# A change to a kernel

A Trainium2 kernel in raw Bass. Each change is traced through the code before it is run; then its result is given, and at the end why.

## The inputs

From the reference program:

~~~python
D_MODEL = 1024
BATCH = 1
SEQ = 1024
DEPTH = 1
MIX_WIDTH = D_MODEL
GLA_WIDTH = MIX_WIDTH // 2
POOL_WIDTH = MIX_WIDTH - GLA_WIDTH
GLA_HEADS = 4
GLA_DV = GLA_WIDTH // GLA_HEADS
GLA_DK = GLA_DV // 2
GLA_KEY_WIDTH = GLA_HEADS * GLA_DK
GLA_GATE_RANK = 16
GLA_TAU = 16.0
GLA_CHUNK = 64
POOL_WINDOWS = (2, 4, 8, 16)
POOL_GROUPS = len(POOL_WINDOWS)
POOL_GROUP_WIDTH = POOL_WIDTH // POOL_GROUPS
PEER_HEADS = 8
PEER_NKEYS = 128
PEER_EXPERTS = PEER_NKEYS * PEER_NKEYS
PEER_QDIM = 256
PEER_HALF = PEER_QDIM // 2
PEER_TOPK = 16
PEER_TOKEN_BLOCK = 128
N_MOD = 6
EPS = 1e-6
IN_SIZES = (GLA_KEY_WIDTH, GLA_KEY_WIDTH, GLA_WIDTH, GLA_WIDTH, GLA_GATE_RANK, GLA_GATE_RANK, POOL_WIDTH)
IN_COLS = sum(IN_SIZES)
IN_SPLITS = tuple(int(s) for s in np.cumsum(IN_SIZES)[:-1])
kernel_name = "hybrid_gla_pool_peer_encoder_layer"
_drawn_inputs = setup_inputs
def setup_inputs(seed: int = 0) -> dict:
    key = jax.random.key(seed)
    ks = jax.random.split(key, 24)
    L, D = DEPTH, D_MODEL
    f32 = jnp.float32
    def nrm(k, shape, scale):
        return jax.random.normal(k, shape, f32) * scale
    def gain(k, shape):
        return 1.0 + 0.01 * jax.random.normal(k, shape, f32)
    return {
        "x": jax.random.normal(ks[0], (BATCH, SEQ, D), f32),
        "c": jax.random.normal(ks[1], (BATCH, D), f32),
        "w_mod": nrm(ks[2], (L, D, N_MOD * D), 0.5 * D ** -0.5),
        "b_mod": nrm(ks[3], (L, N_MOD * D), 0.01),
        "g_pre_mix": gain(ks[4], (L, D)),
        "g_post_mix": gain(ks[5], (L, D)),
        "w_in": nrm(ks[6], (L, D, IN_COLS), D ** -0.5),
        "w_alpha_f": nrm(ks[7], (L, GLA_GATE_RANK, GLA_KEY_WIDTH), GLA_GATE_RANK ** -0.5),
        "b_alpha_f": nrm(ks[8], (L, GLA_KEY_WIDTH), 0.01),
        "w_alpha_b": nrm(ks[9], (L, GLA_GATE_RANK, GLA_KEY_WIDTH), GLA_GATE_RANK ** -0.5),
        "b_alpha_b": nrm(ks[10], (L, GLA_KEY_WIDTH), 0.01),
        "g_gla_head": gain(ks[11], (L, GLA_WIDTH)),
        "w_pool": nrm(ks[12], (L, POOL_GROUPS, POOL_GROUP_WIDTH, POOL_GROUP_WIDTH), POOL_GROUP_WIDTH ** -0.5),
        "pool_scale": gain(ks[13], (L, POOL_WIDTH)),
        "w_out": nrm(ks[14], (L, MIX_WIDTH, D), MIX_WIDTH ** -0.5),
        "g_pre_ffn": gain(ks[15], (L, D)),
        "g_post_ffn": gain(ks[16], (L, D)),
        "w_peer_q": nrm(ks[17], (L, D, PEER_HEADS * PEER_QDIM), D ** -0.5),
        "peer_sub_keys": nrm(ks[18], (L, PEER_HEADS, 2, PEER_NKEYS, PEER_HALF), PEER_HALF ** -0.5),
        "peer_u": nrm(ks[19], (L, PEER_EXPERTS, D), D ** -0.5),
        "peer_v": nrm(ks[20], (L, PEER_EXPERTS, D), PEER_HEADS ** -0.5),
    }
def setup_inputs(seed=0):
    import zlib
    import numpy as np
    out = dict(_drawn_inputs(seed))
    spreads = {}
    factors = {'g_pre_mix': 2.835,
     'g_post_mix': 3.119,
     'b_alpha_f': 7.443,
     'b_alpha_b': 6.528,
     'g_gla_head': 4.303,
     'pool_scale': 3.539,
     'g_post_ffn': 8.0}
    for name, (base, spread) in spreads.items():
        noise = np.random.default_rng([zlib.crc32(name.encode()), seed]).standard_normal(out[name].shape)
        drawn = base * np.exp(spread * noise) if base else spread * noise
        out[name] = jnp.asarray(drawn.astype(out[name].dtype))
    for name, factor in factors.items():
        out[name] = (out[name] * factor).astype(out[name].dtype)
    return out
~~~

## The kernel

This version passes the check below. Parts that the changes do not touch are left out, as marked.

~~~python
from contextlib import ExitStack
import numpy as np
import concourse.bass as bass
from concourse import mybir
F32 = mybir.dt.float32
F32R = mybir.dt.float32r
U32 = mybir.dt.uint32
ALU = mybir.AluOpType
ACT = mybir.ActivationFunctionType
AX = mybir.AxisListType.X
P = 128
D = 1024
S = 1024
# ... lines 14 to 18 left out
GLA_HEADS, GLA_DK, GLA_DV = 4, 64, 128
PAIRS = GLA_HEADS // 2
CHUNK = 64
NCHUNK = S // CHUNK
TAU = 16.0
# ... lines 24 to 26 left out
HEADS, NKEYS, TOPK = 8, 128, 16
QTILES = 2 * HEADS
# ... lines 29 to 100 left out
def modulate_transposed(g, tag, xn, hf, tp, scale, shift, sems, act, dve, pe):
# ... lines 102 to 109 left out
    if act is not None:
        for k in range(KC):
# ... lines 112 to 114 left out
            act.activation(hf[k % 2][:], tp[k % 2][:], ACT.Identity, bias=shift[:, k:k + 1],
                           scale=scale[:, k:k + 1]).then_inc(s_hf, 1)
# ... lines 117 to 122 left out
def mod_column(g, dve, col, w):
    return dve.scalar_tensor_tensor(w, w, 1.0, g.silu_row[:], ALU.mult, ALU.mult, accum_out=g.mod[:, bass.ds(col, 1)])
def modulation(g):
# ... lines 126 to 144 left out
    with nc.psum_tensor("tp_a0", [P, S], F32) as tp0, nc.psum_tensor("tp_a1", [P, S], F32) as tp1, nc.Block() as block:
# ... lines 146 to 160 left out
        def _(act):
# ... lines 162 to 170 left out
            act.activation(g.rstd[:, 0:TT], g.ssq[:, 0:TT], ACT.Sqrt, scale=1.0 / D, bias=g.eps[:]).then_inc(root_ready, 1)
# ... lines 172 to 177 left out
        def _(dve):
# ... lines 179 to 182 left out
            for t in range(TT):
                last = dve.tensor_scalar(x[:, t, :], x[:, t, :], g.rstd[:, t:t + 1], None, ALU.mult)
# ... lines 185 to 193 left out
            dve.scalar_tensor_tensor(g.scale1[:], g.mod[:, KC:2 * KC], 1.0, g.vec("g_pre_mix"), ALU.add, ALU.mult)\
# ... lines 195 to 207 left out
def projections(g):
# ... lines 209 to 235 left out
    with nc.psum_tensor("acc_b0", [P, S], F32) as acc0, nc.psum_tensor("acc_b1", [P, S], F32) as acc1, \
# ... lines 237 to 258 left out
        def _(act):
# ... lines 260 to 279 left out
            def pool_group_out(n):
                act.wait_ge(pool_mm, n + 1)
                act.activation(g.z[:, 8 + n, :], acc[0][:], ACT.Copy, scale=g.vec("pool_scale")[:, n:n + 1])\
# ... lines 283 to 290 left out
        def _(dve):
# ... lines 292 to 313 left out
            dve.scalar_tensor_tensor(g.scale2[:], g.mod[:, 4 * KC:5 * KC], 1.0, g.vec("g_pre_ffn"), ALU.add, ALU.mult)
            dve.tensor_tensor(g.gate_cols[:, 0:KC], g.mod[:, 2 * KC:3 * KC], g.vec("g_post_mix"), ALU.mult)
            dve.tensor_tensor(g.gate_cols[:, KC:], g.mod[:, 5 * KC:6 * KC], g.vec("g_post_ffn"), ALU.mult)
# ... lines 317 to 323 left out
            def pool_group(n, w):
# ... lines 325 to 338 left out
                dve.scalar_tensor_tensor(pooled[:], body, 1.0 / w, p, ALU.mult, ALU.subtract)
                for e in range(2):
                    cols = slice(0, PAD) if e == 0 else slice(S - PAD, S)
                    dve.tensor_tensor(edge_tmp[:, e * PAD:(e + 1) * PAD], src[:, PAD + cols.start:PAD + cols.stop],
                                      edges[:, n, e * PAD:(e + 1) * PAD], ALU.mult)
# ... lines 344 to 384 left out
                    tile_product(pe, acc[s], w_hi[s], w_lo[s], g.a_hi, g.a_lo).then_inc(tile_done, 1)
            pe.wait_ge(lo_ready, QKRP + 1)
            tile_product(pe, acc[0], w_hi[0], w_lo[0], g.a_hi, g.a_lo).then_inc(tile_done, 1)
            pe.wait_ge(lo_ready, QKRP + 1 + VP)
            pe.wait_ge(tile_out, QKRP)
            for t in range(TT):
                if t >= 2:
                    pe.wait_ge(v_out, t - 1)
                if t in POOL_AT:
                    pool_product(POOL_AT[t])
                if t in ROWS_AT:
                    make_rows(ROWS_AT[t])
                dst = acc[1][:, (t % 2) * HALF:(t % 2 + 1) * HALF]
                for k in range(KC):
                    ah, al = g.a_hi[:, k, t * P:(t + 1) * P], g.a_lo[:, k, t * P:(t + 1) * P]
                    pe.matmul(dst, ah, wv_hi[:, k, :], start=k == 0, stop=False)
                    pe.matmul(dst, ah, wv_lo[:, k, :], start=False, stop=False)
                    last = pe.matmul(dst, al, wv_hi[:, k, :], start=False, stop=k == KC - 1)
                last.then_inc(v_done, 1)
            pool_product(3)
            make_rows(3)
def decays(g):
    nc, i, sem = g.nc, g.i, g.sem
    reset = g.at("reset", 68, [P, S])
    la = g.at("la", 72, [P, PAIRS, S])
    prefix = g.at("prefix", 80, [P, PAIRS, S])
    tail = g.at("tail", 88, [P, PAIRS, S])
    e_q = g.at("e_q", 96, [P, PAIRS, S])
    e_inv = g.at("e_inv", 104, [P, PAIRS, S])
    e_end = g.at("e_end", 112, [P, PAIRS, S])
    g.q_dec = [g.at(f"q_dec{d}", (187, 144)[d], [P, PAIRS, S]) for d in range(2)]
    g.k_inv = [g.at(f"k_inv{d}", 128 + 24 * d, [P, PAIRS, S]) for d in range(2)]
    g.k_end = [g.at(f"k_end{d}", 136 + 24 * d, [P, PAIRS, S]) for d in range(2)]
    g.gamma = g.at("gamma", 168, [P, 2, PAIRS, NCHUNK])
    soft = [g.at(f"softplus{n}", 169 + 8 * n, [P, PAIRS, S]) for n in range(2)]
    w_alpha = g.at("w_alpha", 185, [P, GLA_HEADS * GLA_DK])
    consts_in, weights_in = sem("reset_in"), sem("small_w_in")
    logits, logit_out, ln_ready, scan_ready, tail_ready, exps_ready, k_end_done = (sem(n) for n in (
        "logits", "logit_out", "ln_ready", "scan_ready", "tail_ready", "exps_ready", "k_end_done"))
    with ExitStack() as banks:
        lps = [banks.enter_context(nc.psum_tensor(f"logit{n}", [P, S], F32)) for n in range(PAIRS)]
        block = banks.enter_context(nc.Block())
        flat = lambda a: a[:].rearrange("p a b -> p (a b)")
        chunks = lambda a, pair: a[:, pair, :].rearrange("p (n c) -> p n c", c=CHUNK)
        last_of = lambda a, pair: chunks(a, pair)[:, :, CHUNK - 1:CHUNK]
        @block.sync
        def _(sp):
            sp.dma_start(w_alpha[:], i["w_alpha"]).then_inc(weights_in, 16)
            sp.dma_start(reset[:], i["reset"]).then_inc(consts_in, 16)
        @block.tensor
        def _(pe):
            pe.wait_ge(weights_in, 16)
            for d in range(2):
                if d:
                    pe.wait_ge(logit_out, 1)
                rows = slice(64 * d, 64 * d + RANK)
                for pair in range(PAIRS):
                    for half in range(2):
                        cols = slice(half * HALF, (half + 1) * HALF)
                        last = pe.matmul(lps[pair][:, cols], w_alpha[rows, pair * P:(pair + 1) * P], g.za[rows, cols],
                                         start=True, stop=True)
                last.then_inc(logits, 1)
        @block.scalar
        def _(act):
            def softplus(d):
                act.wait_ge(logit_out, d + 1)
                if d:
                    act.wait_ge(scan_ready, d)
                act.activation(flat(soft[0]), flat(la), ACT.Abs)
                act.drain()
                act.activation(flat(soft[0]), flat(soft[0]), ACT.Exp, scale=-1.0)
                act.drain()
                act.activation(flat(soft[1]), flat(soft[0]), ACT.Ln, bias=1.0).then_inc(ln_ready, 1)
            softplus(0)
            for d in range(2):
                act.wait_ge(scan_ready, d + 1)
                for pair in range(PAIRS):
                    act.activation(g.gamma[:, d, pair, :], last_of(prefix, pair).squeeze(2), ACT.Exp, scale=1.0 / TAU)
                act.wait_ge(tail_ready, d + 1)
                b = prefix if d == 0 else e_end
# ... lines 465 to 479 stand in the diff
                bias = g.vec("b_alpha_f" if d == 0 else "b_alpha_b")
                dve.wait_ge(logits, d + 1)
                for pair in range(PAIRS):
                    last = dve.tensor_scalar(la[:, pair, :], lps[pair][:], bias[:, pair:pair + 1], None, ALU.add)
                last.then_inc(logit_out, 1)
            logit(0)
            dve.wait_ge(consts_in, 16)
            for d in range(2):
                dve.wait_ge(logit_out, d + 1)
                dve.wait_ge(ln_ready, d + 1)
                dve.scalar_tensor_tensor(flat(la), flat(la), 0.0, flat(soft[1]), ALU.min, ALU.subtract)
                dve.drain()
                for pair in range(PAIRS):
                    last = dve.tensor_tensor_scan(prefix[:, pair, :], reset[:], la[:, pair, :], 0.0, ALU.mult, ALU.add)
                last.then_inc(scan_ready, 1)
                dve.drain()
                for pair in range(PAIRS):
                    total = last_of(prefix, pair).to_broadcast([P, NCHUNK, CHUNK])
                    if d == 0:
                        last = dve.tensor_tensor(chunks(tail, pair), total, chunks(prefix, pair), ALU.subtract)
                    else:
                        dve.tensor_tensor(tail[:, pair, :], prefix[:, pair, :], la[:, pair, :], ALU.subtract)
                        dve.wait_ge(k_end_done, 1)
                        dve.drain()
                        last = dve.tensor_tensor(chunks(e_end, pair), total, chunks(tail, pair), ALU.subtract)
                last.then_inc(tail_ready, 1)
                if d == 0:
                    logit(1)
                q, k = g.z[:, 0:2, :].rearrange("p a b -> p (a b)"), g.z[:, 2:4, :].rearrange("p a b -> p (a b)")
                dve.wait_ge(exps_ready, 3 * d + 1)
                dve.scalar_tensor_tensor(flat(g.q_dec[d]), q, GLA_DK ** -0.5, flat(e_q), ALU.mult, ALU.mult)
# ... lines 511 to 516 stand in the diff
    k_tok = [g.at(f"k_tok{d}", 68 + 8 * d, [P, TT, PAIRS * P]) for d in range(2)]
    state = g.at("state", 84, [P, 2, PAIRS, NCHUNK, GLA_DV])
    scores = [g.at(f"scores{n}", 169 + 0.5 * n, [P, P]) for n in range(4)]
    kt_ps, kt_out, upd_ps, upd_done, sc_ps, sc_out, o_ps_done, o_out = (sem(n) for n in (
        "kt_ps", "kt_out", "upd_ps", "upd_done", "sc_ps", "sc_out", "o_done", "o_out"))
    o_ssq, o_root, o_rstd = sem("o_ssq"), sem("o_root"), sem("o_rstd")
    junk = g.at("junk_o", 172, [P, GLA_DV])
    g.wo_raw = [g.at(f"wo_raw{s}", kb, [P, D]) for s, kb in enumerate((48, 116, 120, 124))]
    g.wo_in = [sem(f"wo_in{s}") for s in range(WO_RING)]
    steps = NCHUNK - 1
    with ExitStack() as banks:
        bank = lambda name: banks.enter_context(nc.psum_tensor(name, [P, 4, P], F32))
        tr = [bank(f"tr{n}") for n in range(2)]
        upd = [[bank(f"upd{d}{n}") for n in range(2)] for d in range(2)]
        ops = upd
        sps = [bank(f"sps{n}") for n in range(2)]
        block = banks.enter_context(nc.Block())
        groups = [(d, pair, q) for d in range(2) for pair in range(PAIRS) for q in range(TT // 4)]
        chunk_at = lambda d, n: n if d == 0 else NCHUNK - 1 - n
        @block.sync
        def _(sp):
            for n in range(WO_RING):
                sp.dma_start(g.wo_raw[n][:], i["w_out"][:, MIX_ORDER[n], :]).then_inc(g.wo_in[n], 16)
        @block.tensor
        def _(pe):
            for n, (d, pair, q) in enumerate(groups):
                if n >= 2:
                    pe.wait_ge(kt_out, n - 1)
                for t in range(4):
                    cols = slice((4 * q + t) * P, (4 * q + t + 1) * P)
                    last = pe.transpose(tr[n % 2][:, t, :], g.k_end[d][:, pair, cols], g.ident)
                last.then_inc(kt_ps, 1)
            pe.wait_ge(kt_out, len(groups))
            for n in range(steps):
                if n >= 2:
                    pe.wait_ge(upd_done, n - 1)
                for d in range(2):
                    c = chunk_at(d, n)
                    rows = slice(CHUNK * (c % 2), CHUNK * (c % 2) + CHUNK)
                    for pair in range(PAIRS):
                        for h in range(2):
                            head = 2 * pair + h
                            last = pe.matmul(upd[d][n % 2][h * GLA_DK:(h + 1) * GLA_DK, pair, :],
                                             k_tok[d][rows, c // 2, pair * P + h * GLA_DK:pair * P + (h + 1) * GLA_DK],
                                             g.v[rows, c // 2, head * GLA_DV:(head + 1) * GLA_DV], start=True, stop=True)
                last.then_inc(upd_ps, 1)
            def score(n):
                t, head = n // GLA_HEADS, n % GLA_HEADS
                pair, keys = head // 2, slice(GLA_DK * (head % 2), GLA_DK * (head % 2 + 1))
                cols = slice(t * P, (t + 1) * P)
                if n >= 2:
                    pe.wait_ge(sc_out, n - 1)
                for d in range(2):
                    last = pe.matmul(sps[n % 2][:, d, :], g.k_inv[d][keys, pair, cols], g.q_dec[d][keys, pair, cols],
                                     start=True, stop=True)
                last.then_inc(sc_ps, 1)
            score(0)
            for n in range(TT * GLA_HEADS):
                t, head = n // GLA_HEADS, n % GLA_HEADS
                pair, keys = head // 2, slice(GLA_DK * (head % 2), GLA_DK * (head % 2 + 1))
                if n + 1 < TT * GLA_HEADS:
                    score(n + 1)
                pe.wait_ge(sc_out, n + 1)
                if head == 0 and t >= 2:
                    pe.wait_ge(o_out, t - 1)
                if n == 0:
                    pe.wait_ge(upd_done, steps)
                cols = slice(head * GLA_DV, (head + 1) * GLA_DV)
                dst = ops[t % 2][head % 2][:, pair, :]
                pe.matmul(dst, scores[n % 4][:], g.v[:, t, cols], start=True, stop=False)
                for half in range(2):
                    c = 2 * t + half
                    rows = slice(CHUNK * half, CHUNK * (half + 1))
                    for d in range(2):
                        last = pe.matmul(dst[rows, :], g.q_dec[d][keys, pair, c * CHUNK:(c + 1) * CHUNK],
                                         state[keys, d, pair, c, :], start=False, stop=d == 1)
                if head == GLA_HEADS - 1:
                    last.then_inc(o_ps_done, 1)
        @block.vector
        def _(dve):
# ... lines 597 to 604 left out
            for n in range(steps):
                dve.wait_ge(upd_ps, n + 1)
                for d in range(2):
                    c, nxt = chunk_at(d, n), chunk_at(d, n + 1)
                    for pair in range(PAIRS):
                        last = dve.scalar_tensor_tensor(state[:, d, pair, nxt, :], state[:, d, pair, c, :],
                                                        g.gamma[:, d, pair, c:c + 1], upd[d][n % 2][:, pair, :],
                                                        ALU.mult, ALU.add)
# ... lines 613 to 627 left out
        def _(act):
            for t in range(TT):
# ... lines 630 to 638 left out
                act.activation(g.rstd[:, cols], g.ssq[:, cols], ACT.Sqrt, scale=1.0 / GLA_DV, bias=g.eps[:]).then_inc(o_root, 1)
                act.wait_ge(o_rstd, t + 1)
                for head in range(GLA_HEADS):
                    n = t * GLA_HEADS + head
                    last = act.activation(g.o[:, t, head * GLA_DV:(head + 1) * GLA_DV], ops[t % 2][head % 2][:, head // 2, :],
                                          ACT.Copy, scale=g.rstd[:, n:n + 1])
# ... lines 645 to 647 left out
def mix_out(g):
# ... lines 649 to 667 left out
    with ExitStack() as banks:
# ... lines 669 to 671 left out
        flat = lambda a: a[:].rearrange("p a b -> p (a b)")
# ... lines 673 to 701 left out
        def _(act):
# ... lines 703 to 708 left out
            def modulate(t):
# ... lines 710 to 712 left out
                for k in range(KC):
                    last = act.activation(hf[t % 2][:, k, :], otp[t % 2][:, k, :], ACT.Identity,
                                          bias=g.mod[:, 3 * KC + k:3 * KC + k + 1], scale=g.scale2[:, k:k + 1])
# ... lines 716 to 718 left out
            for t in range(TT):
# ... lines 720 to 722 left out
                act.activation(g.rstd[:, 2 * t:2 * t + 1], g.ssq[:, 2 * t:2 * t + 1], ACT.Sqrt, scale=1.0 / D,
# ... lines 724 to 727 left out
                act.activation(g.rstd[:, 2 * t + 1:2 * t + 2], g.ssq[:, 2 * t + 1:2 * t + 2], ACT.Sqrt, scale=1.0 / D,
# ... lines 729 to 735 left out
        def _(dve):
            for k in range(GLA_HEADS):
                dve.wait_ge(ot_ps, k + 1)
                dve.scalar_tensor_tensor(mf[k][:], flat(otp[k % 2]), g.vec("g_gla_head")[:, k:k + 1], g.z[:, 4 + k, :],
                                         ALU.mult, ALU.mult).then_inc(mf_ready, 1)
# ... lines 741 to 750 left out
            for t in range(TT):
# ... lines 752 to 754 left out
                dve.scalar_tensor_tensor(junk_v[:], mps[t % 2][:], g.rstd[:, 2 * t:2 * t + 1], g.gate_rows[:, 0, :],
                                         ALU.mult, ALU.mult)
# ... lines 757 to 764 left out
                dve.tensor_scalar(xn[t % 2][:], xt[t % 2][:], g.rstd[:, 2 * t + 1:2 * t + 2], None, ALU.mult)\
# ... lines 766 to 846 left out
def topk_head(g, dve, h, topk_done):
    flat = lambda a: a.rearrange("p a b -> p (a b)")
# ... lines 849 to 863 left out
    cand, rest = flat(g.cand[:]), flat(g.cand_rest[:])
# ... lines 865 to 881 left out
    dve.tensor_tensor(g.match[:], g.match[:], g.idx[:].unsqueeze(2).to_broadcast(full), ALU.mult)
# ... lines 883 to 885 left out
def finish_topk(g, dve, n, shifted, exps, slots_ready):
# ... lines 887 to 894 left out
    dve.tensor_tensor(g.gates[:], g.gates[:], g.norm[:].unsqueeze(2).to_broadcast([P, HEADS, TOPK]), ALU.mult)\
       .then_inc(slots_ready, 1)
def retrieval_scores(g):
# ... lines 898 to 900 left out
    keys = g.at("keys", 8, [P, QTILES, NKEYS])
# ... lines 902 to 915 left out
    with ExitStack() as banks:
# ... lines 917 to 920 left out
        def _(sp):
            sp.dma_start(keys[:], i["keys"]).then_inc(keys_in, 16)
# ... lines 923 to 977 left out
        def _(pe):
# ... lines 979 to 981 left out
            def score(n, s):
                pe.wait_ge(q_out, n + 1)
                for t in range(TT):
                    last = pe.matmul(sps[s][:, t, :], q[s][:, t * P:(t + 1) * P], keys[:, bass.ds(n, 1), :],
# ... lines 986 to 1019 left out
def expert_sweep_1(g):
# ... lines 1021 to 1038 left out
    with ExitStack() as banks:
# ... lines 1040 to 1094 left out
        def _(pool):
            def step(j, h, half, b, topk, more, switch, opening=False):
                for u in range(2):
                    pool.wait_ge(eq_ready, 2 * b + u + 1)
                    for part in (1, 0):
                        gate = g.slots[:, 2 + part, bass.ds(h * TOK + u * TOK // 2, TOK // 2)]
                        last = pool.tensor_tensor(onehot_2[u][:, :, part, :], onehot_2[u][:, :, 0, :].bitcast(F32),
                                                  gate.unsqueeze(2).to_broadcast([P, TOK // 2, NKEYS]), ALU.mult)
# ... lines 1103 to 1105 left out
        def _(act):
# ... lines 1107 to 1110 left out
            act.activation(g.gates[:], g.gates[:], ACT.Exp).then_inc(g.exps, 1)
            def step(j, h, half, b, topk, more, switch, opening=False):
                for s in range(2):
# ... lines 1114 to 1122 left out
                    if switch and s == 0:
                        act.wait_ge(g.shifted, j + 2)
                        act.activation(g.gates[:], g.gates[:], ACT.Exp).then_inc(g.exps, 1)
# ... lines 1126 to 1179 left out
        def _(pe):
            flat = lambda a: a.rearrange("p a b -> p (a b)")
            def transpose_slots():
                for n, src in enumerate((flat(g.chosen[:, 0]), flat(g.chosen[:, 1]), flat(g.gates[:]))):
# ... lines 1184 to 1205 left out
def expert_sweep_2(g):
# ... lines 1207 to 1222 left out
    with ExitStack() as banks:
# ... lines 1224 to 1258 left out
        def _(act):
# ... lines 1260 to 1266 left out
            def finish(r, t):
# ... lines 1268 to 1276 left out
                act.activation(g.rstd[:, n:n + 1], g.ssq[:, n:n + 1], ACT.Sqrt, scale=1.0 / D, bias=g.eps[:]).then_inc(y_root, 1)
# ... lines 1278 to 1290 left out
        def _(dve):
            def prepare(m, s, turn, gate_turn):
# ... lines 1293 to 1296 left out
                dve.tensor_tensor(cf[s % 2][:].rearrange("p (j t) -> p j t", t=GTOK), gates,
                                  at[s % RING][:].rearrange("p (j t) -> p j t", t=GTOK), ALU.mult).then_inc(cf_r, 1)
# ... lines 1299 to 1302 left out
            def finish(r, t):
# ... lines 1304 to 1307 left out
                dve.scalar_tensor_tensor(y[:, t, :], y[:, t, :], g.rstd[:, n:n + 1], g.gate_rows[:, 1, :],
                                         ALU.mult, ALU.mult).then_inc(y_scaled, 1)
# ... lines 1310 to 1350 left out
def lay_out(a):
# ... lines 1352 to 1370 left out
    return {
# ... lines 1372 to 1385 left out
        "keys": f(one["peer_sub_keys"].reshape(QTILES, NKEYS, P).transpose(2, 0, 1)),
# ... lines 1387 to 1399 left out
~~~

## The check

Each version is built for the chip and then run in the instruction-level simulator with its race detector on. The run must end, and the outputs must be finite and agree with the reference within bounds. A version can fail by a data race, a semaphore race, a deadlock, NaN or inf, wrong values, a read of memory that it has not written, or a refusal by the build. The simulator fills memory that was never written with NaN and refuses most reads of bytes that still belong to an earlier tile.

## Change 1, to the kernel above

~~~diff
--- before.py
+++ after.py
@@ -465,15 +465,14 @@
                 act.activation(flat(e_q), flat(b), ACT.Exp, scale=1.0 / TAU).then_inc(exps_ready, 1)
                 act.activation(flat(e_inv), flat(b), ACT.Exp, scale=-1.0 / TAU).then_inc(exps_ready, 1)
                 act.drain()
-                act.activation(flat(e_end), flat(tail), ACT.Exp, scale=1.0 / TAU).then_inc(exps_ready, 1)
                 if d == 0:
                     softplus(1)
+                act.activation(flat(e_end), flat(tail), ACT.Exp, scale=1.0 / TAU).then_inc(exps_ready, 1)
         @block.gpsimd
         def _(pool):
-            for d in range(2):
-                k = g.z[:, 2:4, :].rearrange("p a b -> p (a b)")
-                pool.wait_ge(exps_ready, 3 * d + 3)
-                pool.tensor_tensor(flat(g.k_end[d]), k, flat(e_end), ALU.mult).then_inc(k_end_done, 1)
+            pool.wait_ge(exps_ready, 3)
+            keys = g.z[:, 2:4, :].rearrange("p a b -> p (a b)")
+            pool.tensor_tensor(flat(g.k_end[0]), keys, flat(e_end), ALU.mult).then_inc(k_end_done, 1)
         @block.vector
         def _(dve):
             def logit(d):
@@ -511,6 +510,8 @@
                 dve.wait_ge(exps_ready, 3 * d + 2)
                 dve.tensor_tensor(flat(g.k_inv[d]), k, flat(e_inv), ALU.mult)
                 dve.drain()
+            dve.wait_ge(exps_ready, 6)
+            dve.tensor_tensor(flat(g.k_end[1]), k, flat(e_end), ALU.mult)
 def attention(g):
     nc, i, sem = g.nc, g.i, g.sem
     g.o = g.at("o", 0, [P, TT, GLA_HEADS * GLA_DV])
~~~

### Trace

1. Diff by hunk.
 - Scalar queue in `decays`: the `e_end` Exp, which reads `tail` and carries the third `exps_ready` increment of each trip, moves below `softplus(1)` for d=0.
 - Gpsimd queue: the loop over d goes. One product writes `g.k_end[0]` after `exps_ready` 3 and raises `k_end_done` to 1.
 - Vector queue: after the loop, a wait for `exps_ready` 6 and a product into `g.k_end[1]` from `k` and `e_end`.

2. Does the move deadlock ScalarE? `softplus(1)` waits for `logit_out` 2 and `scan_ready` 1. VectorE at d=0 raises `scan_ready` to 1, then `tail_ready` to 1, then runs `logit(1)`, which waits only for `logits` 2. TensorE gives that after `logit_out` 1. VectorE reaches its `exps_ready` waits after `logit(1)`, so nothing here needs the moved Exp. At d=1, VectorE waits for `k_end_done` 1, which needs `exps_ready` 3. That comes from the moved Exp, which follows `softplus(1)`, already satisfiable. No cycle.

3. Semaphore values. ScalarE raises `exps_ready` to 1 (`e_q`), 2 (`e_inv`), 3 (`e_end`), then 4, 5, 6 at d=1. All come from one queue in that order, and VectorE waits for 1, 2, 4, 5, 6 while Gpsimd waits for 3. `k_end_done` now ends at 1, and the only printed wait on it is for 1. These counts agree.

4. The new VectorE product: is `k` defined, and are the bytes ready? `k` is set in each loop trip from `g.z[:, 2:4, :]`. `e_end` at d=1 is written by ScalarE and signalled by increment 6. The output `k_end1` is at 160 to 168 KiB, and `softplus0` starts at 169, with `gamma` at 168, so no printed buffer of `decays` shares it. Two fp32 SBUF inputs on VectorE are legal, and a drain precedes it. This access closes.

5. `e_end` between trips: VectorE at d=1 writes `chunks(e_end, pair)` after `dve.wait_ge(k_end_done, 1)`. That follows Gpsimd's read, which follows increment 3, which is the moved Exp's completion. Both the Exp's write and the Gpsimd read are ordered before it.

6. `prefix` and `soft`: the d=1 scan overwrites `prefix`, read by `e_q` and `e_inv` at d=0. VectorE waited for `exps_ready` 2 in trip 0, so it is ordered. `soft[1]` is rewritten by `softplus(1)` only after `scan_ready` 1, past VectorE's read of it. Both close.

7. `tail`: what orders the d=0 Exp's read of it before VectorE's d=1 overwrite? At d=1, pair 0, VectorE runs `dve.tensor_tensor(tail[:, pair, :], prefix[:, pair, :], la[:, pair, :], ALU.subtract)` before `dve.wait_ge(k_end_done, 1)`. Its waits up to there are `exps_ready` 1 and 2, `logit_out` 2 and `ln_ready` 2.
 Formerly `ln_ready` 2 came from an Ln behind the `e_end` Exp, with `act.drain()` between, so it covered the read. Now the Exp that reads `flat(tail)` is issued after that Ln. `ln_ready` 2 says nothing about it, and `exps_ready` 2 comes from `e_inv`, earlier still.

8. Could anything else order the two? The drains on VectorE concern its own queue. The Trainium skill's architecture overview states that engines run in parallel and synchronize only through semaphores. After the Ln's increment, VectorE runs a `scalar_tensor_tensor`, two scans and drains, while ScalarE runs the Exp over 2048 elements. In time the read may well finish first, but no wait makes it so. Pair 1's `tail` write comes after `k_end_done` 1 and is ordered; pair 0's [P, 1024] half is not.

9. Weighing: the queues make progress, counts match, and the new operands are legal and written. The unordered pair is ScalarE's d=0 read of `tail[:, 0, :]` against VectorE's d=1 write of it, present on every schedule as a missing order. Values would probably come out right in simulated time, so a race report is the expected first failure.

Verdict before the run: it fails with a data race (chance of passing: 7 in 100).

### Result

The version failed with a data race.

~~~text
RaceCondition: Single-core race (core 0)
WRITE(tail_1067) without proper synchronization with prior op READ(tail_1067) which is Activation instruction #72, but this WRITE is only synchronized with Activation instructions through #71.
Prior Instruction I-1120 : ACT Activation out=[dt.float32@e_end_1070_set:[[2048, 128], [1, 2048]]] in=[dt.float32@tail_1067_set:[[2048, 128], [1, 2048]], 0, 0.0625, 0] func=ActivationFunctionType.Exp  update:S[exps_ready]++1
Current Instruction I-1163 : DVE TensorTensor out=[dt.float32@tail_1067_set:[[2048, 128], [1, 1024]]] in=[dt.float32@prefix_1066_set:[[2048, 128], [1, 1024]], dt.float32@la_1065_set:[[2048, 128], [1, 1024]]] op=AluOpType.subtract 
~~~

## Trying a fix

Step 7 found this fault: the message's READ is the d=0 `e_end` Exp, I-1120 (Activation #72), and I-1163 is VectorE's pair 0 write of `tail_1067`, synchronized only through #71. The repair tried here supplies a VectorE wait for that Exp, `exps_ready` 3, before the write.

~~~diff
--- before.py
+++ after.py
@@ -498,4 +498,5 @@
                         last = dve.tensor_tensor(chunks(tail, pair), total, chunks(prefix, pair), ALU.subtract)
                     else:
+                        dve.wait_ge(exps_ready, 3)
                         dve.tensor_tensor(tail[:, pair, :], prefix[:, pair, :], la[:, pair, :], ALU.subtract)
                         dve.wait_ge(k_end_done, 1)
~~~

The third `exps_ready` increment rides on the Exp that reads `tail`, so both pair writes now follow it. No cycle arises: that Exp needs only `logit_out` 2 and `scan_ready` 1 through `softplus(1)`, both raised in trip 0. Increment 4 needs `tail_ready` 2, after this wait. The remaining risk is a second race behind the first, perhaps around `e_end` or the new `k_end[1]` product, but their waits and drains look complete. Chance of passing: 94 in 100.

The patched version passed the check.

The run confirms that the added wait for `exps_ready` 3 removes the reported race and that no second fault shows; the patched version was not run on a chip. The patch cures the fault. It gives up overlap of the pair 0 write with the Exp. Moving `dve.wait_ge(k_end_done, 1)` above that write should also order it, because Gpsimd raises `k_end_done` only after its wait for `exps_ready` 3; that version was not run. The forecast's "needs only" is false: the Exp also needs `tail_ready` 1, raised in trip 0.

## Why change 1 failed

The deciding rule is the message's; the Trainium skill's architecture overview also calls unsynchronised concurrent access to the same memory a real hazard. Before the change the Exp stood before `softplus(1)`, whose `act.drain()` calls put its read ahead of the Ln's increment. A run on a chip could give wrong values, but VectorE's other work comes between, so whether the accesses would overlap there is not known.

The trace in hindsight. The verdict before the run was right. Step 7 decided it: it found the exact pair, and step 8 separated pair 0 from pair 1. Its list, "Its waits up to there are", is incomplete: VectorE also waited for `logits` 2, for `consts_in` 16 and for the first-trip values. None of these follows the Exp, so the finding stands.

Step 8's "may well finish first" and step 9's "probably come out right" are guesses, not run. The result settles the doubt over `tail`. The patched version agrees with steps 2 to 6 as far as the simulator shows, since it keeps the moved Exp and the new `k_end[1]` product.

To carry over. When an instruction moves below one that signals a semaphore, check every wait that used to cover its reads as well as its writes, and compare each later overwrite of its inputs and each later use or overwrite of its output, slice by slice, with a wait or an explicit drain that the moved instruction's completion still has to satisfy.
